# A change to a kernel

A Trainium2 kernel in raw Bass. Each change is traced through the code before it is run; then its result is given, and at the end why.

## The inputs

From the reference program:

~~~python
D_MODEL = 2048
BATCH = 1
SEQ = 256
DEPTH = 2
HEAD_DIM = 128
MIX_WIDTH = 2048
Q_BLOCK = 128
ROPE_THETA = 10000.0
EPS = 1e-6
MASKED = -1e30
FORCED = 1e9
NSA_HEADS = 8
NSA_KV_GROUPS = 2
NSA_CMP_LEN = 32
NSA_CMP_STRIDE = 16
NSA_CMP_HIDDEN = 256
NSA_SEL_LEN = 64
NSA_SEL_TOPN = 16
NSA_WINDOW = 512
DIFF_HEADS = 4
DIFF_QK_DIM = 64
DIFF_V_DIM = 128
DSA_HEADS = 12
DSA_KV_HEADS = 4
IDX_HEADS = 16
IDX_DIM = 64
DSA_TOPK_MAX = 256
MEM_HEADS = 4
MEM_LEN = 256
EVEN_SPLITS = (
    NSA_HEADS * HEAD_DIM,
    6 * NSA_KV_GROUPS * HEAD_DIM,
    NSA_HEADS * 3,
    NSA_HEADS * HEAD_DIM,
    DIFF_HEADS * 2 * DIFF_QK_DIM,
    DIFF_HEADS * 2 * DIFF_QK_DIM,
    DIFF_HEADS * DIFF_V_DIM,
    DIFF_HEADS * DIFF_V_DIM,
    MEM_HEADS * HEAD_DIM,
    MEM_HEADS * HEAD_DIM,
)
EVEN_IN = sum(EVEN_SPLITS)
ODD_IN = sum(ODD_SPLITS)
DEPTH_2 = 1
POOL_WIDTH = 1024
POOL_WINDOWS = (2, 4, 8, 16)
POOL_GROUPS = len(POOL_WINDOWS)
POOL_GROUP = POOL_WIDTH // POOL_GROUPS
def setup_inputs(seed=0):
    out = dict(first_inputs(seed))
    for name, value in second_inputs(seed + 1).items():
        if name != "x":
            out[name + "_2"] = value
    return out
def setup_inputs(seed=0):
    import zlib
    import numpy as np
    out = dict(_drawn_inputs(seed))
    spreads = {}
    factors = {'norm_gain': 3.049,
     'mem_norm_gain': 8.0,
     'mem_qk_gain': 8.0,
     'nsa_qk_gain': 8.0,
     'diff_qk_gain': 5.539,
     'diff_lambda': 7.103,
     'diff_subln_gain': 6.381,
     'dsa_qk_gain': 8.0,
     'g_mix_2': 4.806,
     'g_cross_2': 8.0,
     'g_mem_2': 8.0,
     'g_ffn_2': 64.0,
     'g_final_2': 7.839}
    for name, (base, spread) in spreads.items():
        noise = np.random.default_rng([zlib.crc32(name.encode()), seed]).standard_normal(out[name].shape)
        drawn = base * np.exp(spread * noise) if base else spread * noise
        out[name] = __import__('jax').numpy.asarray(drawn.astype(out[name].dtype))
    for name, factor in factors.items():
        out[name] = (out[name] * factor).astype(out[name].dtype)
    return out
~~~

## The kernel

This version passes the check below. Parts that the changes do not touch are left out, as marked.

~~~python
import math
from contextlib import ExitStack
import concourse.bass as bass
from concourse import mybir
import numpy as np
F32 = mybir.dt.float32
F32R = mybir.dt.float32r
BF16 = mybir.dt.bfloat16
I32 = mybir.dt.int32
U32 = mybir.dt.uint32
ALU = mybir.AluOpType
ACT = mybir.ActivationFunctionType
AX = mybir.AxisListType.X
P = 128
D = 2048
S = 256
NT = S // P
KC = D // P
DH = 128
EPS = 1e-6
# ... lines 21 to 26 stand in the diff
E1 = 128
EA_KV, EA_G, EA_Z, EB, EM, EVEN_IN = 1024, 2560, 2584, 3608, 5656, 6680
OI, OZ, OM, ODD_IN = 2560, 3664, 5200, 6224
def tables():
    f = np.float32
    out = {}
    out["ident"] = np.eye(P, dtype=f)
    t = np.arange(S)
    def rot(pos, half, theta):
        inv = (f(theta) ** (-np.arange(half, dtype=f) / f(half))).astype(f)
        ang = pos.astype(f)[:, None] * inv[None, :]
        c, s = np.cos(ang), np.sin(ang)
        return np.concatenate([c, c, -s, s], axis=1).astype(f)
# ... lines 40 to 68 left out
class Item:
    def __init__(self, src, shape):
        self.src, self.shape = src, shape
        self.size = int(np.prod(shape))
def build(nc, A, out):
    with ExitStack() as ctx:
        build_in(nc, A, out, ctx)
def build_in(nc, A, out, ctx):
    def sb(name, shape, dt=F32):
        return ctx.enter_context(nc.sbuf_tensor(name, shape, dt))
    def sem(name):
        return ctx.enter_context(nc.semaphore(name))
    ps = ctx.enter_context(nc.psum_tensor("ps", [P, 8, 512], F32))
    sb("to_2048", [P, 480])
# ... lines 83 to 91 stand in the diff
    work = sb("work", [P, WORK])
    ident = sb("ident", [P, P])
    identb = sb("identb", [P, P], BF16)
    causal = sb("causal", [P, NT, S], BF16)
    mask2 = sb("mask2", [P, NT, S], BF16)
    gains = sb("gains", [P, 7, KC])
    small = sb("small", [P, 256])
    def W(off, *shape):
        n = int(np.prod(shape))
        assert off + n <= WORK, (off, shape)
        v = work[:, off:off + n]
        if len(shape) == 2:
            v = v.rearrange("p (a b) -> p a b", a=shape[0])
# ... lines 105 to 108 left out
    hi_done = sem("hi_done")
    lo_done = sem("lo_done")
    item_used = sem("item_used")
    evac_act = sem("evac_act")
    evac_dve = sem("evac_dve")
# ... lines 114 to 116 left out
    norm_r = sem("norm_r")
# ... lines 118 to 190 left out
    class Gemm:
        def __init__(self, w, c0, c1, dst, step=COLS, order=(0, 1, 2, 3)):
# ... lines 193 to 196 left out
            self.act0, self.dve0 = evacs[-1]
            self.adds = dst is None
            for c in range(c0, c1, step):
# ... lines 200 to 202 left out
                for j in order if c == c0 else range(4):
                    at = 4 * KC // 4 * P * c + j * P * 4 * n
                    items.append(Item(w[at:at + P * 4 * n].rearrange("(p x) -> p x", p=P), (4, n)))
    class OutGemm:
        def __init__(self, w, parts, columns):
            self.first, self.parts = len(items) // 4, parts
            self.act0, self.dve0 = evacs[-1]
            self.steps = [[(j, c, j == part[0], j == part[-1]) for c in cols for j in part]
                          for part, cols in zip(parts, columns)]
            for j, c, _, _ in self.steps[0] + self.steps[1]:
                at = 4 * KC // 4 * P * COLS * c + j * P * 4 * COLS
                items.append(Item(w[at:at + P * 4 * COLS].rearrange("(p x) -> p x", p=P), (4, COLS)))
# ... lines 215 to 217 left out
    Y = W(0, NT, D)
# ... lines 219 to 223 left out
    B_PROJ = W(4096, NT, 2048)
    BQT, BKT = W(8192, 8, S), W(10240, 4, S)
    A_PROJ = W(11520, NT, 3608)
# ... lines 227 to 232 left out
    C_PROJ = W(4096, NT, 5200)
# ... lines 234 to 238 left out
    g_memkv = [None, None]
    g_m = [None, None]
    g_out = [None, None]
    g_memkv[0] = Gemm(part("mem_w_kv", 0), 0, 1024, ("split2", MKV, MV[0]))
    g_memkv[1] = Gemm(part("mem_w_kv", 1), 0, 1024, ("split2", MKV1, MV1))
    g_m[0] = Gemm(part("even_w", EM), 0, EVEN_IN - EM, M_PROJ)
    g_akv = Gemm(part("even_w", EA_KV), 0, EA_G - EA_KV, A_PROJ[:, :, EA_KV:EA_G])
    g_b = Gemm(part("even_w", EB), 0, EM - EB, B_PROJ)
# ... lines 247 to 250 left out
    for j in range(2):
        for q in range(4):
            items.append(Item(A["cmp_w1"][j, q], (8, CMP_HID)))
    g_gz = Gemm(part("even_w", EA_G), 0, EB - EA_G, A_PROJ[:, :, EA_G:EB], STEP_GZ)
    g_out[0] = OutGemm(part("w_out", 0), ((2, 3), (0, 1)), ((0, 1, 2, 3), (2, 3, 0, 1)))
    g_m[1] = Gemm(part("odd_w", OM), 0, ODD_IN - OM, M_PROJ, order=(2, 3, 0, 1))
    g_ci = Gemm(part("odd_w", OI), 0, OZ - OI, C_PROJ[:, :, OI:OZ], STEP_CI)
    g_c = Gemm(part("odd_w", 0), 0, OI, C_PROJ)
    g_cz = Gemm(part("odd_w", OZ), 0, OM - OZ, C_PROJ[:, :, OZ:OM])
# ... lines 260 to 314 left out
    def row_turn(src, gain, quarters=(0, 1, 2, 3), shift=0):
        blocks = []
        for k in [4 * q + e for q in quarters for e in (0, 2)]:
            blocks.append(([src[:, t, (k + i - shift) * P:(k + i - shift + 1) * P] for i in range(2) for t in range(NT)],
                           [(hT_hi[:, k + i], hT_lo[:, k + i], (i * S, (i + 1) * S),
# ... lines 320 to 364 left out
    plan["raw"] = head_turn(heads_of(A_PROJ, EA_KV, 4), RAWT)
# ... lines 366 to 384 left out
    ROPE_C = W(23952, 256)
    VIS = W(24208, NT, 16)
    CH = W(23440, 2, CMP_HID)
# ... lines 388 to 464 left out
    PQT = W(0, KC, S)
# ... lines 466 to 485 left out
    gsm = sb("gsm", [P, 4, P])
    LAM = W(11264, 4, 64)
    GFIN = W(16384, D)
    XG = W(4096, NT, 1024)
    posi = sb("posi", [P, NT], I32)
    inv2 = sb("inv2", [P, 16])
    block = ctx.enter_context(nc.Block())
    @block.sync
    def _(sp):
        for c, landing in ((0, mem_half), (D // 2, mem_in)):
            for t in range(NT):
                sp.dma_start(Y[:, t, c:c + D // 2], A["mem"][t * P:(t + 1) * P, c:c + D // 2]).then_inc(landing, 16)
        for n in range(n_static):
            it = items[n]
            if n == 0:
                sp.wait_ge(mem_half, 32)
# ... lines 502 to 508 stand in the diff
                for t in range(NT):
                    sp.dma_start(x[:, t], A["x"][0, t * P:(t + 1) * P]).then_inc(x_in, 16)
        uu = A["w_u_t"]
        vv = A["w_v_2"][0].rearrange("(r c) d -> c r d", c=E1)
        for n, (what, q) in enumerate(order):
# ... lines 514 to 520 stand in the diff
            sp.wait_ge(dve_out, t + 1)
            sp.dma_start(out[0, t * P:(t + 1) * P, 1024:2048], x[:, t, 1024:2048]).then_inc(out_done, 16)
    AT_MK_ROOTS, AT_MK_HEADS, AT_MK_TURN = 2, 3, 5
    AT_MEM_ROOTS, AT_MEM_HEADS, AT_MEM_TURN, AT_MEM = 2, 3, 4, 6
    AT_RAW, AT_K, AT_K_ROOTS, AT_K_HEADS = 13, 17, 19, 20
    AT_B_SQUARES, AT_B_ROOTS, AT_B_HEADS, AT_B_TURN, AT_B, AT_BLK = 24, 26, 27, 31, 35, 36
    AT_AQ, AT_AQ_ROOTS, AT_AQ_HEADS = 40, 42, 43
    AT_CH, AT_SUB, AT_SUB_ROOTS, AT_SUB_HEADS, AT_KCN, AT_ROWS = 47, 48, 49, 50, 49, 52
    AT_CMP, AT_CMP_ROOTS, AT_CMP_HEADS, AT_KCT, AT_GATES, AT_QK = 51, 52, 53, 56, 58, 57
    AT_DQ_TURN, AT_DILATED = 1, 5
    AT_C_SILU = 44
    AT_ANGLES, AT_POOL, AT_POOLED, AT_DQ, AT_DK = 6, 10, 14, 18, 26
    AT_ROPE, AT_TURN, AT_SCORES, AT_SQUARES, AT_C_KEYS, AT_ROOTS, AT_HEADS = 13, 17, 21, 26, 30, 36, 37
    class Steps:
# ... lines 535 to 551 left out
        def begin(self, g):
            self.slot, self.base = -1, g if isinstance(g, int) else 4 * g.first
# ... lines 554 to 574 left out
        def side(self, program, n):
            if program is not None:
                self.slot = n - self.base
# ... lines 578 to 583 left out
    def _(pe):
# ... lines 585 to 606 left out
            next(steps)
            turns[name][1] += 1
        def gemm(g, side=None, turned=None, turning=None):
            n_full = sum(w == g.step for w in g.widths)
            def group(i, q, width, turned=None, turning=None, order=(0, 1, 2, 3)):
                par = (g.first + q) % 2
                for j in range(4):
                    if turned:
                        pe.wait_ge(turn_dve, turn_counts[plan[turned].first + 2 * j + 2][1])
                    pe.wait_ge(lo_done, 4 * i + (4 * g.first + j + 1))
                    n = 4 * g.first + j
                    for k in range(4):
                        c = 4 * order[j] + k
# ... lines 620 to 627 stand in the diff
                    mm.then_inc(item_used, 1)
                    if turned and j == 0:
                        turn_pair(turned)
                    if turning and j in turning[1]:
                        turn_pair(turning[0])
                    if side is not None:
                        st.side(side, 4 * (g.first + i) + j)
            def emptied(i):
                if not isinstance(i, int) or g.dve0 + i - 1 > 0:
                    if not g.adds:
                        pe.wait_ge(evac_act, i + (g.act0 - 1))
                    pe.wait_ge(evac_dve, i + (g.dve0 - 1))
            pairs = n_full // 2 if n_full >= 4 and side is None and not turned and not turning else 0
# ... lines 641 to 655 left out
        def out_part(g, p, rows=None, ahead=0, turning=None, side=None):
            first, sum0, steps = g.part(p)
            for _ in range(ahead):
                turn_pair(rows)
            n_sum = sum0
            for m, (j, c, begins, ends) in enumerate(steps):
                n = first + m
                if begins:
                    pe.wait_ge(evac_act, g.act0 - (n_sum == 0))
                    pe.wait_ge(evac_dve, g.dve0 + n_sum - 1)
                if rows:
                    pe.wait_ge(turn_dve, turn_counts[plan[rows].first + 2 * g.parts[p].index(j) + 2][1])
                if g is g_out2 and p == 0:
                    pe.wait_ge(mix_lo, 4 * j + 4)
                pe.wait_ge(lo_done, n + 1)
                for k in range(4):
# ... lines 672 to 678 stand in the diff
                mm.then_inc(item_used, 1)
                n_sum += ends
                if ahead and m == 0 and len(g.parts[p]) > ahead:
                    turn_pair(rows)
                if turning and m in turning[1]:
                    turn_pair(turning[0])
                st.side(side, n)
        def turn(T):
            for _ in turn_steps(T):
                pass
        def turn_steps(T):
            for b, (srcs, outs) in enumerate(T.blocks):
                n = T.first + b
# ... lines 692 to 771 left out
        def cross_side():
            yield
            pe.wait_ge(evac_act, g_xk.act0 + 1)
# ... lines 775 to 783 left out
        def attended(T):
            pe.wait_ge(o_used, T.first + len(T.units))
        def qk_phases():
            for _ in range(3):
                st.meet()
        def cmp_gemm(side):
            for j in range(2):
                pe.wait_ge(evac_act, cmp_act0 - 1 + j)
                pe.wait_ge(evac_dve, cmp_dve0 - 1 + j)
                for q in range(4):
                    n = 4 * cmp_first + 4 * j + q
                    pe.wait_ge(lo_done, n + 1)
                    pe.wait_ge(blk_lo, 4 * j + q + 1)
# ... lines 797 to 804 stand in the diff
                        mm = pe.matmul(o, lo, wh, start=False, stop=last)
                    mm.then_inc(item_used, 1)
                    st.side(side, n)
        def first_side():
            yield from memory_side(0)
            yield from st.until(AT_RAW)
            pe.wait_ge(evac_act, g_akv.act0 + 1)
            pe.wait_ge(evac_dve, g_akv.dve0 + 1)
            attended(plan["am0"])
            yield from turn_steps(plan["raw"])
            yield from st.until(AT_B_TURN + 1)
            st.take()
            yield from turn_steps(plan["bq"])
# ... lines 818 to 823 left out
            pe.wait_ge(evac_act, cmp_act0 + 2)
# ... lines 825 to 908 left out
        gemm(g_memkv[0], turned="mem0")
        gemm(g_memkv[1], turning=("x0", (0, 1, 2)))
        side = keys_side()
        st.begin(g_m[0])
        gemm(g_m[0], side, turned="x0")
        st.rest(side)
        side = first_side()
        st.begin(g_akv)
        gemm(g_akv, side)
        gemm(g_b, side)
        gemm(g_aq, side)
        cmp_gemm(side)
        gemm(g_gz, side, turning=("y0a", (2, 3)))
# ... lines 922 to 928 left out
        gemm(g_m[1], turned="x1")
# ... lines 930 to 933 left out
        gemm(g_cz, side, turning=("y1a", (3,)))
# ... lines 935 to 966 left out
        st.meet()
        turn(plan["xq"])
        st.meet()
        attend(plan["ax"])
        st.meet()
        turn(plan["y3"])
        st.meet()
        for j in range(4):
            n = 4 * co_first + j
            pe.wait_ge(lo_done, n + 1)
            for t in range(NT):
                o = ps[:, 2 * (j % 2) + t, :]
                if j >= 2 and t == 0:
# ... lines 980 to 986 stand in the diff
            mm.then_inc(item_used, 1)
        def scaled_pair(q):
            pe.wait_ge(rows_act, q + 1)
            pe.wait_ge(rows_dve, q + 1)
            turn_pair("x4")
        pe.wait_ge(evac_dve, co_dve0 + 4)
        scaled_pair(0)
        scaled_pair(1)
        def key_scores(g):
            if g == 0:
                turned(plan["sk"])
            pe.wait_ge(evac_act, pq_act0 + g + 1)
            pe.wait_ge(evac_dve, pq_dve0 + g + 1)
# ... lines 1000 to 1008 left out
        for g in range(4):
            if g >= 2:
                pe.wait_ge(evac_act, pq_act0 + g - 1)
                pe.wait_ge(evac_dve, pq_dve0 + g - 1)
            for j in range(4):
                n = 4 * (pq_first + g) + j
                pe.wait_ge(lo_done, n + 1)
                if g == 0:
                    pe.wait_ge(turn_dve, turn_counts[plan["x4"].first + 2 * j + 2][1])
                for k in range(4):
                    for c in range(4):
                        o = ps[:, 2 * (g % 2) + c // 2, (c % 2) * S:(c % 2 + 1) * S]
                        a = k * 512 + c * P
# ... lines 1022 to 1032 stand in the diff
                    scaled_pair(j + 2)
                if g == 0 and j == 2:
                    turn(plan["sk"])
                if j == 2 and g > 0:
                    key_scores(g - 1)
        key_scores(3)
        st.meet()
        def activations(i, s, q):
            pe.wait_ge(lo_done, 4 * i + (u_first[q] + s + 1))
            if q > 0:
# ... lines 1043 to 1060 stand in the diff
            mm.then_inc(item_used, 1)
        def dense(i, s):
            n = s + 1
            b = s % 2
            pe.wait_ge(rows_ready, 4 * i + n)
            pe.wait_ge(hot_ready, 4 * i + n)
            pe.wait_ge(kept, 4 * i + n)
            for k in range(TG):
                o = ps[:, 2 + 2 * b + k // 4, (k % 4) * E1:(k % 4 + 1) * E1]
                for n in range(3):
                    mm = pe.matmul(o, hot_r[:, b, k // 2, :, k % 2], hot_g[:, b, k // 2, n, :, k % 2],
                                   start=n == 0, stop=n == 2)
            mm.then_inc(gate_ready, 1)
        def outputs(i, s, q, first, last):
            pe.wait_ge(lo_done, 4 * i + (v_first[q] + s + 1))
            pe.wait_ge(c_lo_done, 4 * i + (c_first[q] + s + 1))
            fresh = range(8) if q == 0 else range(2) if q <= LASTU else ()
            ends = range(2) if q < LASTU else range(8) if q > LASTU else ()
            for b in range(8):
# ... lines 1080 to 1086 stand in the diff
                if last and b < 7 and b in ends:
                    mm.then_inc(bank_done, 1)
            mm.then_inc(item_used, 1)
        LOOPS = QTR // RAW
        with pe.Fori(0, LOOPS) as i:
            for s in range(RAW):
                activations(i, s, 0)
        st.take()
        turn(plan["keys"])
        pe.drain().then_inc(gate_ready, 2)
        with pe.Fori(0, LOOPS) as i:
            for s in range(RAW):
                activations(i, s, 1)
# ... lines 1100 to 1136 left out
    ROPE = ROPE_A
    ROPE64 = W(23440, NT, 128)
    ROPE_IN = W(14496, NT, 256)
    ROPE64_IN = W(21632, NT, 128)
    @block.scalar
    def _(act):
        st = Steps(act, act_step)
        late = [0]
        sqs = [0]
        norms = [0]
        def load(dst, src):
            act.dma_start(dst, src).then_inc(late_in, 16)
            late[0] += 16
# ... lines 1150 to 1159 stand in the diff
                n = deferred.pop() + 2
                split(n // 4, n % 4, items[n].size if n < n_static else 2048)
        def ahead(n, last=False):
            settle()
            if last:
                deferred.append(n)
                return
            n += 2
            split(n // 4, n % 4, items[n].size if n < n_static else 2048)
        turns = {}
        def turn_pair(name):
            if name not in turns:
                turns[name] = turn_steps(plan[name])
            next(turns[name])
        def gemm(g, side=None, turned=None, turning=None, rows=None):
            def evac(i):
                if g.adds:
                    return
                act.wait_ge(item_used, 4 * (g.first + i) + 4)
                par, w = (g.first + i) % 2, g.widths[i]
                dst = g.dst[1 + i][:, 0, 0:w] if isinstance(g.dst, tuple) else g.dst[:, 0, i * g.step:i * g.step + w]
                act.wait_ge(norm_r, norms[0])
                act.activation(dst, ps[:, 2 * par, 0:w], ACT.Copy, scale=sm(NR)).then_inc(evac_act, 1)
# ... lines 1183 to 1221 left out
        def turn_steps(T):
            for b, (srcs, outs) in enumerate(T.blocks):
                n = T.first + b
                if T.split:
                    act.wait_ge(turn_ready, n + 1)
                    for hi, lo, (c0, c1), gain in outs:
                        act.activation(hi, ps[:, 4 + n % 4, c0:c1], ACT.Copy,
                                       scale=1.0 if gain is None else gain).then_inc(turn_act, 1)
                elif n % 2 == 0:
                    act.wait_ge(turn_ready, n + 1)
                    for dst, (r0, r1), (c0, c1), scale in outs:
# ... lines 1233 to 1235 left out
                        act.activation(dst, src, ACT.Copy, scale=scale or 1.0).then_inc(turn_act, 1)
# ... lines 1237 to 1241 left out
        def attend_steps(T):
            N = len(T.units)
            lag = 2 if T.aside and T.rework else 1
            for r in range(N + lag):
# ... lines 1246 to 1256 left out
                if r >= lag:
# ... lines 1258 to 1264 left out
                    act.activation(PTB[:, n % 2, 0:m], ps[:, pt, 0:m * P].rearrange("p (m q) -> p m q", m=m),
                                   ACT.Copy).then_inc(pt_ready, 1)
# ... lines 1267 to 1285 left out
                load(dst, src)
            tot = sum(j[1] for j in jobs)
            act.activation(sm(SS, tot), sm(SS, tot), ACT.Sqrt)
            if mid:
                mid()
            loaded()
            st.meet()
            if end:
                end()
            st.meet()
        def silu(ap):
            act.activation(ap, ap, ACT.Silu)
        def gain_rows(pairs):
# ... lines 1299 to 1304 stand in the diff
            yield from st.pair_at(AT_MK_ROOTS)
            tot = sum(j[1] for j in J_mk)
            act.activation(sm(SS, tot), sm(SS, tot), ACT.Sqrt)
            yield from st.pair_at(AT_MK_HEADS)
            yield from st.pair_at(AT_MK_TURN)
            yield from st.until(AT_MK_TURN + 1)
            yield from turn_steps(plan["mk0"])
            yield from turn_steps(plan["mk1"])
        def cross_side():
            yield
# ... lines 1315 to 1320 stand in the diff
            tot = sum(j[1] for j in J_mq)
            act.activation(sm(SS, tot), sm(SS, tot), ACT.Sqrt)
            if l == 0:
                for kept, src in ((mk_kept, MK1), (mv_kept, MV1)):
                    act.dma_start(kept, src).then_inc(kv_out, 16)
                gain_rows([(0, A["diff_qk_gain"][0, 0]), (1, A["diff_qk_gain"][0, 1]), (2, A["nsa_qk_gain"][0, 2])])
                load(LAM.rearrange("p a b -> p (a b)"),
                     A["diff_lambda"][0].rearrange("a b -> (a b)").partition_broadcast(P))
                load(ROPE64, A["rope64"])
                load(ROPE_A, A["rope128"])
                load(PET, A["pe_t"])
                load(W2, A["cmp_w2"])
                load(ROPE_C, A["rope_cmp"])
# ... lines 1334 to 1340 left out
            yield from st.until(AT_MEM_TURN + 1)
            yield from turn_steps(plan[f"mq{l}"])
            yield from st.until(AT_MEM)
            yield from attend_steps(plan[f"am{l}"])
        def block(m):
            if m >= 2:
                act.wait_ge(item_used, 4 * cmp_first + m - 1)
            act.activation(c_hi[:, m % 2], WINDOWS[:, m // 4, m % 4 * S:(m % 4 + 1) * S], ACT.Copy).then_inc(blk_hi, 1)
        def first_side():
            yield from memory_side(0)
            act.wait_ge(kv_out, 32)
            yield from st.until(AT_RAW)
            yield from turn_steps(plan["raw"])
# ... lines 1354 to 1359 stand in the diff
            yield from st.pair_at(AT_K_ROOTS)
            tot = sum(j[1] for j in J_ak)
# ... lines 1362 to 1367 stand in the diff
            yield from st.pair_at(AT_B_ROOTS)
            tot = sum(j[1] for j in J_b)
            act.activation(sm(SS, tot), sm(SS, tot), ACT.Sqrt)
            gain_rows([(2, A["diff_subln_gain"][0])])
            yield from st.pair_at(AT_B_HEADS)
            act.activation(sm(LAMC, 2), sm(LAMC + 2, 2), ACT.Exp)
            yield from st.until(AT_B_TURN - 1)
            yield from st.pair_at(AT_B_TURN)
            gain_rows([(j, A["nsa_qk_gain"][0, j]) for j in range(2)])
            block(0)
            block(1)
            yield from st.until(AT_B_TURN + 1)
            yield from turn_steps(plan["bq"])
# ... lines 1381 to 1387 left out
            for m in range(2, 8):
                block(m)
                next(steps)
                if st.slot == AT_AQ:
                    act.wait_ge(evac_act, g_aq.act0 + 2)
# ... lines 1393 to 1422 left out
            yield from st.pair_at(AT_CMP)
            yield from squares(J_cmp)
            yield from st.until(AT_CMP_ROOTS - 1)
            yield from st.pair_at(AT_CMP_ROOTS)
            act.activation(sm(SS, 2), sm(SS, 2), ACT.Sqrt)
            for g in range(2):
                for r in range(4):
                    act.dma_start(VBD[64 * g + 16 * r:64 * g + 16 * r + N_CMP, r * P:(r + 1) * P], VCR[0:N_CMP, g]
                                  ).then_inc(vbd_in, 16)
            yield from st.pair_at(AT_CMP_HEADS)
            yield from st.until(AT_KCT)
            yield from turn_steps(plan["kct"])
            yield from st.until(AT_QK)
# ... lines 1436 to 1441 stand in the diff
        def compressed(r):
            if r == 2:
                act.wait_ge(comp_soft, 1)
                act.activation(PC, PC, ACT.Exp).then_inc(comp_exp, 1)
            if r == 6:
                act.wait_ge(comp_mm, 2)
                act.activation(PCT, ps[:, 3, 0:2 * P].rearrange("p (t k) -> p t k", t=NT), ACT.Copy
                               ).then_inc(comp_turned, 1)
        def dilated_side():
            yield from st.until(AT_DQ_TURN - 1)
            yield from turn_steps(plan["dq"])
            yield from turn_steps(plan["dk"])
            yield from st.until(AT_DILATED - 1)
            yield from st.meet_at(AT_DILATED)
            yield from attend_steps(plan["ad"])
        def pool_side():
# ... lines 1458 to 1465 left out
            for b in range(2):
                act.activation(MIXT[:, 2 * b:2 * b + 2], ps[:, 4 + b, :].rearrange("p (a t) -> p a t", a=2), ACT.Copy)
# ... lines 1468 to 1474 left out
        def index_side():
# ... lines 1476 to 1485 left out
            for v in range(16):
# ... lines 1487 to 1490 left out
                if v % 2 == 1 and st.slot == AT_SQUARES - 1:
                    yield from st.pair_at(AT_SQUARES)
                    act.wait_ge(evac_act, g_c.act0 + 3)
                    act.wait_ge(evac_dve, g_c.dve0 + 3)
                    sums = squares(J_c, SQ_C)
                elif v % 2 == 1:
                    if st.slot in (AT_SQUARES, AT_SQUARES + 1):
                        next(sums)
                    yield
            yield from st.until(AT_C_KEYS)
            load(ROPE_IN, A["rope128"])
            act.wait_ge(evac_act, g_c.act0 + 4)
            act.wait_ge(evac_dve, g_c.dve0 + 4)
            yield from sums
            loaded()
            yield from st.until(AT_ROOTS - 1)
            yield from st.pair_at(AT_ROOTS)
            tot = sum(j[1] for j in J_c)
# ... lines 1509 to 1514 stand in the diff
                yield
        load(ident[:], A["ident"])
        load(gains[:], A["gains"])
        gain_rows([(3, A["mem_qk_gain"][0, 0]), (1, A["mem_qk_gain"][0, 1]), (2, A["mem_qk_gain"][1, 1])])
        loaded()
        st.meet()
        act.dma_start(W(SCR, NT, S), A["causal"]).then_inc(const_in, 16)
        act.dma_start(W(SCR + 1024, P), A["ident"]).then_inc(const_in, 16)
        act.activation(sm(144), sm(145), ACT.Copy)
        turn_pair("mem0")
        turn_pair("mem0")
        split(0, 0, 2048)
        turn_pair("mem0")
        deferred.append(-1)
        gemm(g_memkv[0], turned="mem0", rows=Y)
        gemm(g_memkv[1], turning=("x0", (0, 1, 2)))
        side = keys_side()
        st.begin(g_m[0])
        gemm(g_m[0], side, turned="x0", rows=x)
        st.rest(side)
        side = first_side()
        st.begin(g_akv)
        gemm(g_akv, side)
        gemm(g_b, side)
        gemm(g_aq, side)
        def hidden(j):
            act.wait_ge(item_used, 4 * cmp_first + 4 * j + 4)
            act.activation(CH[0:32, j], ps[0:32, 2 * ((cmp_first + j) % 2), 0:CMP_HID], ACT.Silu).then_inc(evac_act, 1)
# ... lines 1543 to 1549 left out
        gemm(g_gz, side, turning=("y0a", (2, 3)))
# ... lines 1551 to 1561 left out
        gemm(g_m[1], turned="x1", rows=x)
# ... lines 1563 to 1566 left out
        gemm(g_cz, side, turning=("y1a", (3,)))
# ... lines 1568 to 1587 left out
        for c in range(8):
            act.wait_ge(mix_ready, c // 2 + 1)
            act.activation(hT_hi[:, c], ps[:, 4 + c // 2, (c % 2) * S:(c % 2 + 1) * S], ACT.Copy,
# ... lines 1591 to 1629 left out
        def scale_rows(q):
            act.activation(Y[:, 0, q * 512:(q + 1) * 512], x[:, 0, q * 512:(q + 1) * 512], ACT.Copy, scale=sm(NR)
# ... lines 1632 to 1638 left out
        def pq_evac(g):
            act.wait_ge(item_used, 4 * (pq_first + g) + 4)
            act.activation(PQT[:, 4 * g:4 * g + 2], ps[:, 2 * (g % 2), :].rearrange("p (a t) -> p a t", a=2),
                           ACT.Copy).then_inc(evac_act, 1)
        def take_scores(g):
            act.wait_ge(key_ready, 2 * g + 1)
            act.activation(SC[:, 0, 4 * g:4 * g + 4], ps[:, 4 + 2 * g % 4, :].rearrange("p (a t) -> p a t", a=4),
                           ACT.Copy).then_inc(key_act, 1)
# ... lines 1647 to 1661 left out
        def activate(i, s, q):
# ... lines 1663 to 1667 left out
            act.wait_ge(item_used, 4 * i + (u_first[q] + s + 1))
# ... lines 1669 to 1671 left out
        def keep(i, s):
            act.wait_ge(gate_used, 4 * i + (s + 3))
            act.wait_ge(gates_out[s % 2], 32 * i + 16 * (s // 2 + 1))
            act.activation(STAGE[:, s % 2].rearrange("p (e t) -> p e t", t=TG),
                           ps[:, 2 + 2 * (s % 2):4 + 2 * (s % 2), :].rearrange("p a (t e) -> p e (a t)", t=TG // 2)[:, QTR:E1],
                           ACT.Copy).then_inc(kept, 1)
# ... lines 1678 to 1701 left out
        def high(i, s, q):
            if not isinstance(i, int) or 4 * i + s >= 2 or q > LASTU:
                act.wait_ge(item_used, 4 * i + (v_first[q] + s - 1))
            act.activation(c_hi[:, s % 2], CTS[q % 2][:, bass.ds(4 * i + s, 1)].rearrange("p a t -> p (a t)"),
                           ACT.Copy).then_inc(c_hi_done, 1)
# ... lines 1707 to 1719 left out
        for q in range(PARTS):
            def v_step(i, s, last):
                if not (last and s == 3):
# ... lines 1723 to 1725 left out
                if not (last and (s >= 2 and q == PARTS - 1 or s == 3 and q != LASTU)):
# ... lines 1727 to 1763 left out
        for t in range(NT):
            act.wait_ge(fin_r, t + 1)
            act.wait_ge(fin_mul, 2 * t + 2)
            act.activation(x[:, t, 0:1024], XG[:, t], ACT.Copy, scale=sm(136 + t)).then_inc(act_out, 1)
# ... lines 1768 to 1771 left out
    def _(pool):
        pool.wait_ge(fin_in, 16)
        for t in range(NT):
            for b in range(4 * t, 4 * t + 2):
                pool.wait_ge(fin_add, b + 1)
                piece = slice((b % 4) * 512, (b % 4 + 1) * 512)
                pool.tensor_tensor(XG[:, t, piece], x[:, t, piece], GFIN[:, piece], ALU.mult).then_inc(fin_mul, 1)
    @block.vector
    def _(dve):
        st = Steps(dve, dve_step)
        done = st.done
        sqs = [0]
        reworked = [0]
# ... lines 1785 to 1791 stand in the diff
            if deferred:
                n = deferred.pop() + 2
                split(n // 4, n % 4, items[n].size if n < n_static else 2048)
        def ahead(n, last=False):
            settle()
            if last:
                deferred.append(n)
                return
            n += 2
            split(n // 4, n % 4, items[n].size if n < n_static else 2048)
        turns = {}
        def turn_pair(name):
            if name not in turns:
                turns[name] = turn_steps(plan[name])
            next(turns[name])
        def gemm(g, side=None, turned=None, turning=None, normed=False):
            def evac(i):
                dve.wait_ge(item_used, 4 * (g.first + i) + 4)
# ... lines 1810 to 1814 left out
                else:
                    dst = g.dst[1 + i][:, 1, 0:w] if isinstance(g.dst, tuple) else g.dst[:, 1, i * g.step:i * g.step + w]
# ... lines 1817 to 1832 left out
        def out_part(g, p, rows=None, fore=0, turning=None, side=None):
            first, sum0, steps = g.part(p)
            n_sum = sum0
            def evac(m):
                dve.wait_ge(item_used, first + m + 1)
                for t in range(NT):
                    xs = x[:, t, steps[m][1] * COLS:(steps[m][1] + 1) * COLS]
# ... lines 1840 to 1855 left out
        def norm_part(slot, short):
            if slot == (1 if short else 3):
                norms[0] += 1
                dve.wait_ge(norm_sum, 2 * norms[0])
                dve.tensor_scalar(sm(NSUM, 2), sm(NSUM, 2), 1.0 / D, EPS, ALU.mult, ALU.add).then_inc(norm_var, 1)
# ... lines 1861 to 1971 left out
        def qk_steps(jobs, mid, rope_table, at=None, off0=0, scratch=(SQ, TA, TB_, TAB)):
# ... lines 1973 to 2003 left out
            for k, ((src, n, dh, g, scale, rope, where), o) in enumerate(zip(jobs, offs)):
# ... lines 2005 to 2007 left out
                if rope:
                    if table_of != (g, where == "cmp"):
# ... lines 2010 to 2012 left out
                        base = rope_table if dh == DH else ROPE64
                        if where == "cmp":
                            tab, base = W(table, 1, 2 * dh), ROPE_C.unsqueeze(1)
# ... lines 2016 to 2018 left out
                        dve.tensor_tensor(tab[:, :, 0:dh], base[:, :, 0:dh], bb(gb), ALU.mult)
                        dve.tensor_tensor(tab[:, :, dh:dh + half], base[:, :, dh:dh + half], bb(gb[:, half:dh]),
                                          ALU.mult)
                        done(dve.tensor_tensor(tab[:, :, dh + half:2 * dh], base[:, :, dh + half:2 * dh],
# ... lines 2023 to 2081 left out
        def first_side():
# ... lines 2083 to 2085 left out
            yield from turn_steps(plan["raw"])
            raw_turn = plan["raw"]
# ... lines 2088 to 2317 left out
        gemm(g_memkv[0], turned="mem0", normed=True)
# ... lines 2319 to 2321 left out
        gemm(g_memkv[1], turning=("x0", (0, 1, 2)))
        side = keys_side()
        st.begin(g_m[0])
        gemm(g_m[0], side, turned="x0", normed=True)
        st.rest(side)
        side = first_side()
        st.begin(g_akv)
        gemm(g_akv, side)
        gemm(g_b, side)
# ... lines 2331 to 2334 left out
        gemm(g_gz, side, turning=("y0a", (2, 3)))
# ... lines 2336 to 2344 left out
        gemm(g_m[1], turned="x1", normed=True)
# ... lines 2346 to 2349 left out
        gemm(g_cz, side, turning=("y1a", (3,)))
# ... lines 2351 to 2365 left out
        for c in range(8):
            dve.wait_ge(mix_hi, c - c % 2 + 2)
            dve.scalar_tensor_tensor(out=hT_lo[:, c], in0=ps[:, 4 + c // 2, (c % 2) * S:(c % 2 + 1) * S],
                                     scalar=sm(176 + c), in1=hT_hi[:, c].bitcast(F32), op0=ALU.mult,
# ... lines 2370 to 2389 left out
        for j in range(4):
            ahead(4 * co_first + j, j == 3)
            dve.wait_ge(item_used, 4 * co_first + j + 1)
# ... lines 2393 to 2399 left out
        dve.tensor_scalar(sm(NSUM, 2), sm(NSUM, 2), 1.0 / D, EPS, ALU.mult, ALU.add).then_inc(norm_var, 1)
# ... lines 2401 to 2412 left out
        def pq_evac(g):
            dve.wait_ge(item_used, 4 * (pq_first + g) + 4)
# ... lines 2415 to 2545 left out
        def add_halves(i, s, q):
            dve.wait_ge(item_used, 4 * i + (u_first[q] + s + 1))
            dve.tensor_reduce(CTS[q % 2][:, bass.ds(4 * i + s, 1)].rearrange("p a t -> p (a t)"),
                              ps[:, s % 2, :].rearrange("p (n t) -> p t n", n=2), AX, ALU.add).then_inc(sums_done, 1)
        def weave():
            def step(i, s, last=False):
                if not (last and s == RAW - 1):
# ... lines 2553 to 2562 left out
        def u_part(q):
            def step(i, s, last=False):
                if not (last and s == RAW - 1):
# ... lines 2566 to 2569 left out
                elif not isinstance(i, int) or i > 0:
# ... lines 2571 to 2592 left out
        for q in range(PARTS):
# ... lines 2594 to 2597 left out
            def v_step(i, s, last):
                if not (last and s == 3):
# ... lines 2600 to 2602 left out
                if not (last and (s >= 2 and q == PARTS - 1 or s == 3 and q != LASTU)):
# ... lines 2604 to 2625 left out
            def bank_ends(b):
                if b < 7:
                    dve.wait_ge(bank_done, 2 * min(q, LASTU) + b + 1)
                else:
                    dve.wait_ge(item_used, v_first[q] + QTR)
# ... lines 2631 to 2638 left out
        def variance(t):
            dve.wait_ge(fin_sum, 4 * t + 4)
            done(dve.tensor_reduce(sm(136 + t), sm(128 + 4 * t, 4), AX, ALU.add))
            dve.tensor_scalar(sm(136 + t), sm(136 + t), 1.0 / D, EPS, ALU.mult, ALU.add).then_inc(fin_var, 1)
# ... lines 2643 to 2662 left out
def kernel(**inputs):
# ... lines 2664 to 2669 left out
    a["gains"] = c(np.concatenate(rows).reshape(7, KC, P).transpose(2, 0, 1))
# ... lines 2671 to 2676 left out
    def cut(w, step=COLS):
        rows, width = w.shape
        out_ = []
        for c0 in range(0, width, step):
# ... lines 2681 to 2688 left out
    for c0, c1, step in ((EM, EVEN_IN, COLS), (EB, EM, COLS), (EA_KV, EA_G, COLS), (0, EA_KV, COLS), (EA_G, EB, STEP_GZ)):
        a[f"even_w.{c0}"] = cut(w[:, c0:c1], step)
    w = a.pop("odd_w_in")[0]
    for c0, c1, step in ((OM, ODD_IN, COLS), (OI, OZ, STEP_CI), (0, OI, COLS), (OZ, OM, COLS)):
# ... lines 2693 to 2697 left out
    a["cmp_w1"] = c(a.pop("nsa_cmp_w1")[0].reshape(2, 4, 8, P, CMP_HID).transpose(0, 1, 3, 2, 4)).reshape(2, 4, P, 2048)
    a["w_u_t"] = c(a.pop("w_u_2")[0].reshape(E1, E1, KC, P).transpose(1, 3, 2, 0)).reshape(E1, P, KC * E1)
# ... lines 2700 to 2706 left out
    o = nc.dram_tensor("out_0", (1, S, D), F32, kind="ExternalOutput").ap()
# ... lines 2708 to 2710 left out
~~~

## The check

Each version is built for the chip and then run in the instruction-level simulator with its race detector on. The run must end, and the outputs must be finite and agree with the reference within bounds. A version can fail by a data race, a semaphore race, a deadlock, NaN or inf, wrong values, a read of memory that it has not written, or a refusal by the build. The simulator fills memory that was never written with NaN and refuses most reads of bytes that still belong to an earlier tile. The race detector takes semaphore waits and drains, with what follows from them, as order. Queue order serves between TensorE's matmuls and transposes, except in the row-tile case below; on another engine it does not order a compute instruction's write after an earlier compute instruction's read, whatever the distance. It also counts as data races, when nothing orders them, two engines on one PSUM bank and 32-partition quadrant, reads included; two matmuls from different row tiles of one tiling mode into one bank and quadrant; and two Pool instructions in which different Q7 cores both read or both write the same 16 partitions, the cores being counted from each operand's start partition. A wait on an engine's compute instruction covers its earlier compute instructions. Most reads of SBUF or PSUM bytes last written under another tensor's name are refused, padding included.

## Change 1, to the kernel above

~~~diff
--- before.py
+++ after.py
@@ -21,6 +21,7 @@
 MASKED = -1e30
 TAKEN = -3e38
 RAW = 4
+RAW_AT = 4096 + 4 * (NT * D + KC * 2 * S)
 COLS = 512
 STEP_GZ, STEP_CI = 352, 368
 N_CMP, CMP_STRIDE, CMP_LEN, CMP_HID = 15, 16, 32, 256
@@ -83,9 +84,9 @@
     x = sb("x", [P, NT, D])
     hT = sb("hT", [P, KC, 2, S], F32R)
     hT_hi, hT_lo = hT[:, :, 0], hT[:, :, 1]
-    raw = sb("raw", [P, RAW, 2048])
-    w_hi = sb("w_hi", [P, 2, 2048], F32R)
-    w_lo = sb("w_lo", [P, 2, 2048], F32R)
+    w_lo = sb("w_lo", [P, RAW, 2048], F32R)
+    w_hi = sb("w_hi", [P, RAW, 2048], F32R)
+    raw = nc.alloc_sbuf_tensor_at("raw", [P, RAW, 2048], F32, offset=RAW_AT)
     c_hi = sb("c_hi", [P, 2, S], F32R)
     c_lo = sb("c_lo", [P, 2, S], F32R)
     WORK = 24928
@@ -502,7 +503,7 @@
             if n == 2:
                 sp.wait_ge(mem_in, 32)
             if n >= RAW:
-                sp.wait_ge(lo_done, n - RAW + 1)
+                sp.wait_ge(item_used, n - RAW + 1)
             dst = raw[:, n % RAW, 0:it.size]
             sp.dma_start(dst, it.src).then_inc(landed[n % RAW], 16)
             if n == RAW - 1:
@@ -514,7 +515,7 @@
             base, src = n_static + QTR * n, uu if what == "U" else vv
             with sp.Fori(0, QTR // RAW) as i:
                 for s in range(RAW):
-                    sp.wait_ge(lo_done, 4 * i + (base + s - RAW + 1))
+                    sp.wait_ge(item_used, 4 * i + (base + s - RAW + 1))
                     sp.dma_start(raw[:, s], src[bass.ds(4 * i + (q * QTR + s), 1)].rearrange("a p c -> p (a c)")
                                  ).then_inc(landed[s], 16)
         for t in range(NT):
@@ -620,8 +621,8 @@
                         for t in range(NT):
                             o = ps[:, 2 * par + t, 0:width]
                             hi, lo = hT_hi[:, c, t * P:(t + 1) * P], hT_lo[:, c, t * P:(t + 1) * P]
-                            wh = w_hi[:, j % 2, k * width:(k + 1) * width]
-                            wl = w_lo[:, j % 2, k * width:(k + 1) * width]
+                            wh = w_hi[:, j, k * width:(k + 1) * width]
+                            wl = w_lo[:, j, k * width:(k + 1) * width]
                             pe.matmul(o, hi, wh, start=(j + k == 0), stop=False)
                             pe.matmul(o, hi, wl, start=False, stop=False)
                             mm = pe.matmul(o, lo, wh, start=False, stop=(j == 3 and k == 3))
@@ -672,7 +673,7 @@
                     for t in range(NT):
                         o = ps[:, 2 * ((g.first + n_sum) % 2) + t, :]
                         hi, lo = hT_hi[:, 4 * j + k, t * P:(t + 1) * P], hT_lo[:, 4 * j + k, t * P:(t + 1) * P]
-                        wh, wl = w_hi[:, n % 2, k * COLS:(k + 1) * COLS], w_lo[:, n % 2, k * COLS:(k + 1) * COLS]
+                        wh, wl = w_hi[:, n % RAW, k * COLS:(k + 1) * COLS], w_lo[:, n % RAW, k * COLS:(k + 1) * COLS]
                         pe.matmul(o, hi, wh, start=begins and k == 0, stop=False)
                         pe.matmul(o, hi, wl, start=False, stop=False)
                         mm = pe.matmul(o, lo, wh, start=False, stop=ends and k == 3)
@@ -797,8 +798,8 @@
                     for l in range(8):
                         o = ps[0:32, 2 * ((cmp_first + j) % 2), 0:CMP_HID]
                         hi, lo = c_hi[:, q % 2, l * 32:l * 32 + 32], c_lo[:, q % 2, l * 32:l * 32 + 32]
-                        wh = w_hi[:, n % 2, l * CMP_HID:(l + 1) * CMP_HID]
-                        wl = w_lo[:, n % 2, l * CMP_HID:(l + 1) * CMP_HID]
+                        wh = w_hi[:, n % RAW, l * CMP_HID:(l + 1) * CMP_HID]
+                        wl = w_lo[:, n % RAW, l * CMP_HID:(l + 1) * CMP_HID]
                         first, last = q + l == 0, q == 3 and l == 7
                         pe.matmul(o, hi, wh, start=first, stop=False)
                         pe.matmul(o, hi, wl, start=False, stop=False)
@@ -980,7 +981,7 @@
                     pe.wait_ge(evac_dve, co_dve0 + j - 1)
                 for k in range(4):
                     hi, lo = hT_hi[:, k, t * P:(t + 1) * P], hT_lo[:, k, t * P:(t + 1) * P]
-                    wh, wl = w_hi[:, n % 2, k * 512:(k + 1) * 512], w_lo[:, n % 2, k * 512:(k + 1) * 512]
+                    wh, wl = w_hi[:, n % RAW, k * 512:(k + 1) * 512], w_lo[:, n % RAW, k * 512:(k + 1) * 512]
                     pe.matmul(o, hi, wh, start=(k == 0), stop=False)
                     pe.matmul(o, hi, wl, start=False, stop=False)
                     mm = pe.matmul(o, lo, wh, start=False, stop=(k == 3))
@@ -1022,11 +1023,11 @@
                         first = j + k == 0 and c % 2 == 0
                         last = j == 3 and k == 3
                         kc = 4 * j + k
-                        pe.matmul(o, w_hi[:, n % 2, a:a + P], hT_hi[:, kc], start=first, stop=False,
+                        pe.matmul(o, w_hi[:, n % RAW, a:a + P], hT_hi[:, kc], start=first, stop=False,
                                   skip_group_check=True)
-                        pe.matmul(o, w_hi[:, n % 2, a:a + P], hT_lo[:, kc], start=False, stop=False,
+                        pe.matmul(o, w_hi[:, n % RAW, a:a + P], hT_lo[:, kc], start=False, stop=False,
                                   skip_group_check=True)
-                        mm = pe.matmul(o, w_lo[:, n % 2, a:a + P], hT_hi[:, kc], start=False, stop=last,
+                        mm = pe.matmul(o, w_lo[:, n % RAW, a:a + P], hT_hi[:, kc], start=False, stop=last,
                                        skip_group_check=True)
                 mm.then_inc(item_used, 1)
                 if g == 0 and j < 2:
@@ -1043,18 +1044,18 @@
                 pe.wait_ge(sums_done, 4 * i + ((q - 1) * QTR + s + 1))
                 for k0 in range(0, KC, 2):
                     for k in (k0, k0 + 1):
-                        pe.matmul(ps[:, s % 2, :], w_hi[:, s % 2, k * P:(k + 1) * P],
+                        pe.matmul(ps[:, s % 2, :], w_hi[:, s, k * P:(k + 1) * P],
                                   hT[:, k].rearrange("p n t -> p (n t)"), start=(k == 0), stop=False,
                                   skip_group_check=True)
                     for k in (k0, k0 + 1):
-                        mm = pe.matmul(ps[:, s % 2, 0:S], w_lo[:, s % 2, k * P:(k + 1) * P], hT_hi[:, k], start=False,
+                        mm = pe.matmul(ps[:, s % 2, 0:S], w_lo[:, s, k * P:(k + 1) * P], hT_hi[:, k], start=False,
                                        stop=(k == KC - 1), skip_group_check=True)
                 mm.then_inc(item_used, 1)
                 return
             pe.wait_ge(gelu_done, 4 * i + (s + 1))
             o = ps[:, s % 2, 0:S]
             for k in range(KC):
-                wh, wl = w_hi[:, s % 2, k * P:(k + 1) * P], w_lo[:, s % 2, k * P:(k + 1) * P]
+                wh, wl = w_hi[:, s, k * P:(k + 1) * P], w_lo[:, s, k * P:(k + 1) * P]
                 pe.matmul(o, wh, hT_hi[:, k], start=(k == 0), stop=False)
                 pe.matmul(o, wh, hT_lo[:, k], start=False, stop=False)
                 mm = pe.matmul(o, wl, hT_hi[:, k], start=False, stop=(k == KC - 1))
@@ -1080,7 +1081,7 @@
                 t, n = b // 4, b % 4
                 o = ps[:, b, :]
                 ch, cl = c_hi[:, s % 2, t * P:(t + 1) * P], c_lo[:, s % 2, t * P:(t + 1) * P]
-                wh, wl = w_hi[:, s % 2, n * 512:(n + 1) * 512], w_lo[:, s % 2, n * 512:(n + 1) * 512]
+                wh, wl = w_hi[:, s, n * 512:(n + 1) * 512], w_lo[:, s, n * 512:(n + 1) * 512]
                 pe.matmul(o, ch, wh, start=first and b in fresh, stop=False, skip_group_check=True)
                 pe.matmul(o, ch, wl, start=False, stop=False, skip_group_check=True)
                 mm = pe.matmul(o, cl, wh, start=False, stop=last and b in ends, skip_group_check=True)
@@ -1150,10 +1151,8 @@
         def loaded():
             act.wait_ge(late_in, late[0])
         def split(q, s, size):
-            if not isinstance(q, int) or 4 * q + s >= 2:
-                act.wait_ge(item_used, 4 * q + (s - 1))
             act.wait_ge(landed[s], 16 * q + 16)
-            act.activation(w_hi[:, s % 2, 0:size], raw[:, s, 0:size], ACT.Copy).then_inc(hi_done, 1)
+            act.activation(w_hi[:, s, 0:size], raw[:, s, 0:size], ACT.Copy).then_inc(hi_done, 1)
         deferred = []
         def settle():
             if deferred:
@@ -1299,6 +1298,7 @@
             for slot, ap in pairs:
                 load(gsm[:, slot, 0:ap.shape[-1]], ap.partition_broadcast(P))
         def keys_side():
+            act.wait_ge(evac_act, g_memkv[1].act0 + 2)
             act.wait_ge(evac_dve, g_memkv[1].dve0 + 2)
             yield from squares(J_mk)
             yield from st.until(AT_MK_ROOTS - 1)
@@ -1315,6 +1315,7 @@
             yield from turn_steps(plan["xk"])
         def memory_side(l):
             loaded()
+            act.wait_ge(evac_act, g_m[l].act0 + 2)
             act.wait_ge(evac_dve, g_m[l].dve0 + 2)
             yield from squares(J_mq)
             yield from st.pair_at(AT_MEM_ROOTS)
@@ -1354,6 +1355,7 @@
             loaded()
             yield from st.until(AT_K - 1)
             yield from st.pair_at(AT_K)
+            act.wait_ge(evac_act, g_akv.act0 + 3)
             act.wait_ge(evac_dve, g_akv.dve0 + 3)
             yield from squares(J_ak)
             yield from st.until(AT_K_ROOTS - 1)
@@ -1362,6 +1364,7 @@
             act.activation(sm(SS, tot), sm(SS, tot), ACT.Sqrt)
             yield from st.pair_at(AT_K_HEADS)
             yield from st.until(AT_B_SQUARES)
+            act.wait_ge(evac_act, g_b.act0 + 2)
             act.wait_ge(evac_dve, g_b.dve0 + 2)
             yield from squares(J_b)
             yield from st.until(AT_B_ROOTS - 1)
@@ -1436,6 +1439,7 @@
             yield from turn_steps(plan["aq"])
             yield from turn_steps(plan["ak"])
             yield from st.until(AT_GATES)
+            act.wait_ge(evac_act, g_gz.act0 + 3)
             act.wait_ge(evac_dve, g_gz.dve0 + 3)
             act.activation(GATE, A_PROJ[:, :, EA_G:EA_Z], ACT.Sigmoid)
             silu(A_PROJ[:, :, EA_Z:EB])
@@ -1509,6 +1513,7 @@
             act.activation(sm(SS, tot), sm(SS, tot), ACT.Sqrt)
             yield from st.pair_at(AT_HEADS)
             yield from st.until(AT_C_SILU)
+            act.wait_ge(evac_act, g_cz.act0 + 3)
             act.wait_ge(evac_dve, g_cz.dve0 + 3)
             for t in range(NT):
                 silu(C_PROJ[:, t, 3664:5200])
@@ -1785,7 +1790,7 @@
         norms = [0]
         def split(q, s, size):
             dve.wait_ge(hi_done, 4 * q + (s + 1))
-            dve.tensor_tensor(w_lo[:, s % 2, 0:size], raw[:, s, 0:size], w_hi[:, s % 2, 0:size].bitcast(F32),
+            dve.tensor_tensor(w_lo[:, s, 0:size], raw[:, s, 0:size], w_hi[:, s, 0:size].bitcast(F32),
                               ALU.subtract).then_inc(lo_done, 1)
         deferred = []
         def settle():
~~~

### Trace

1. The hunks, in order.
 - `RAW_AT` is a new constant.
 - SBUF: `w_lo` and `w_hi` grow from 2 to 4 slots. `raw` becomes a tensor placed at `RAW_AT`.
 - SP, static items and the `Fori` items: the wait before a landing DMA moves from `lo_done` to `item_used`, same counts.
 - PE: `group`, `out_part`, `cmp_gemm`, the four-item loop, the `pq` loop, `activations` and `outputs` index slots by `j`, `n % RAW` or `s` instead of modulo 2.
 - ACT `split`: the `item_used` wait goes and the slot becomes `s`.
 - ACT sides: six added waits on `evac_act` (memkv, m, akv, b, gz, cz).
 - DVE `split`: the slot becomes `s`.

2. Space. Before: `raw` 4·2048·4 = 32768 bytes, `w_hi` and `w_lo` 16384 each, 65536 in all. After: `w_lo` 32768 and `w_hi` 32768, again 65536. `raw` lies over them, so `c_hi` and everything later keep their addresses, provided that the placed tensor does not advance the allocator. The code around `alloc_sbuf_tensor_at` is not printed.

3. Where does `raw` lie? `NT * D` = 2·2048 = 4096 elements and `KC * 2 * S` = 16·2·256 = 8192, so `RAW_AT` = 4096 + 4·12288 = 53248. `x` takes 16384 bytes and `hT` 32768, so `w_lo` starts 49152 bytes after `x`. `raw` equals `w_lo` slot for slot exactly if `x` starts at byte 4096. The tensor before `x` is `sb("to_2048", [P, 480])`, 1920 bytes. It ends on a 2048 boundary if the allocator stood 128 bytes past one. A start at 128 would give 2048 and shift `raw` by 512 elements; a start at 2176 would give 4096. The allocator's starting byte is not printed. The constant is written as 4096 beside a tensor named for 2048, which reads as a measured address with the name meaning a boundary. This stays the open point. The following steps take `raw[s]` as the bytes of `w_lo[s]`.

4. Can the landing DMA overwrite a slot in use? For n = 4, SP waits `item_used` ≥ 1, so item 0's matmuls have completed. Those matmuls waited `lo_done` ≥ 1, which covers DVE's read of `raw[0]` and `w_hi[0]`; that waited `hi_done` ≥ 1, which covers ACT's read. For n = 9, slot 1, the wait is 6, so items 0 to 5 are used, and item 5 held slot 1. In the loop with i = 0, s = 0 the wait is `base - 3`, so item `base - 4` is used. In the last trip the same difference of 4 holds. PE increments `item_used` once per item in every printed consumer, as DVE increments `lo_done` once per `split`. Closed.

5. Who writes each name before its read? DMA writes `raw[s]`. ACT reads `raw` and writes `w_hi[:, s, 0:size]`. DVE reads `raw` and writes `w_lo[:, s, 0:size]` over the same bytes, after which PE reads `w_lo`, last written under that name. The next DMA makes the bytes `raw` again. With a 352-wide step, size is 4·352 = 1408 and PE reads at most element 4·352, so no tail is read. No refused read arises.

6. Is the in-place subtract sound? Its output has the start, step and 4-byte element size of `in0`. The Trainium skill's VectorE page gives fp32 `tensor_tensor` only the 1× mode, so no second half is written ahead of its read. Its overlap warning concerns two-port modes of single-source ops. ACT's read of `raw` precedes through `hi_done`. Closed.

7. ACT's `split` lost its wait. May `w_hi[s]` be written while PE reads it? For item 6, slot 2, ACT waits `landed[2]` ≥ 32. That DMA was issued after `item_used` ≥ 3, so item 2, the last reader of slot 2, is finished. Items 0 to 3 need no earlier reader. `landed[s]` cannot count two transfers at once, since the next one waits until the item is used. Closed by the DMA's wait.

8. Do the slots agree? `first = len(items) // 4` and `Gemm` adds four items per step, so item 4·(first + i) + j has slot j. `out_part`, `cmp_gemm`, the four-item loop and the `pq` loop use n modulo 4. The U and V phases use s from 0 to 3, the same s as `landed[s]` and `raw[:, s]`. Agreement depends on `n_static` and `QTR` being multiples of 4, which the existing `landed[n % RAW]` beside `landed[s]` also requires; the definitions are left out.

9. Deadlock? `ahead(n)` splits item n + 2, whose DMA needs item n - 2 used. PE can finish item n - 2 because its split was issued two calls before that one. At n = 0, items 0 to 3 land without an `item_used` wait. At the V phase's start the same distance holds. The old ACT wait, `item_used` ≥ N - 1 for item N, was stricter than the DMA's N - 3. No cycle appears.

10. What else did the removed ACT wait order? `item_used` ≥ N - 1 covered PE's item N - 2, hence `hi_done` for it and ACT's own earlier instructions. The chain survives through `landed`, but reaches back only to item N - 4. Reads by ACT of ACT's fresh evacuations may therefore be exposed: `squares(J_mk)`, `squares(J_mq)`, `squares(J_ak)`, `squares(J_b)`, GATE with A's `silu`, and C's `silu`. Each has an added wait. J_c already has `act.wait_ge(evac_act, g_c.act0 + 4)`, and the aq reads have `g_aq.act0 + 2`.

11. Are those thresholds reachable? memkv: 1024/512 = 2 evacuations. m: 1024/512 = 2. akv: 1536/512 = 3, waited at slot 17 after items 0 to 11. b: 2 of 4, waited at slot 24, when b's items 12 to 23 of the side's count are past. gz: 1024 columns by 352, so 3, at slot 60 after items 44 to 55. cz: 1536/512 = 3, at slot 44 after 12 + 20 + 12 items. `act0` is the count before the group, as PE's `emptied` uses it (group i needs `act0 + i - 1`). ACT has issued each evacuation earlier in its own order, on the slot counts; the issuing loop itself is left out. No self-block is shown.

12. ACT writes to `hT_hi` after PE reads: turns wait `turn_ready`, a PE increment that covers earlier matmuls. `block(m)` and `high` keep their own `item_used` waits for `c_hi`. Any ACT scratch reuse inside `squares` lies in left-out lines and cannot be decided.

13. Weighing. The riskiest new access is the DMA into `raw`, over bytes that PE reads as `w_lo`; `sp.wait_ge(item_used, n - RAW + 1)` closes it. The residual doubts are the unseen start address of `x`, where a mismatch would give clobbered slots or a race, and an unprinted same-engine dependence on ACT. No printed line shows a fault, so the forecast is a pass.

Verdict before the run: it passes the check (chance of passing: 70 in 100).

### Result

The version passed the check. It also gave the right result on a Trainium2 chip.

## Why change 1 passed

A near version failed with a data race:

~~~text
RaceCondition: Single-core race (core 0)
READ(work) without proper synchronization with prior op WRITE(work) which is Activation instruction #479, but this READ is only synchronized with Activation instructions through #478.
Prior Instruction I-12671 : ACT Activation wait:S[norm_r]>=3 out=[dt.float32@work_set+8784:[[24928, 128], [1, 512]]] in=[dt.float32@ps_set:[[4096, 128], [1, 512]], 0, dt.float32@small_set+190:[[256, 128], [1, 1]], 0] func=ActivationFunctionType.Copy  update:S[evac_act]++1
[cut]
~~~

From that version to this one:

~~~diff
--- before.py
+++ after.py
@@ -1299,4 +1299,5 @@
                 load(gsm[:, slot, 0:ap.shape[-1]], ap.partition_broadcast(P))
         def keys_side():
+            act.wait_ge(evac_act, g_memkv[1].act0 + 2)
             act.wait_ge(evac_dve, g_memkv[1].dve0 + 2)
             yield from squares(J_mk)
@@ -1315,4 +1316,5 @@
         def memory_side(l):
             loaded()
+            act.wait_ge(evac_act, g_m[l].act0 + 2)
             act.wait_ge(evac_dve, g_m[l].dve0 + 2)
             yield from squares(J_mq)
@@ -1354,4 +1356,5 @@
             yield from st.until(AT_K - 1)
             yield from st.pair_at(AT_K)
+            act.wait_ge(evac_act, g_akv.act0 + 3)
             act.wait_ge(evac_dve, g_akv.dve0 + 3)
             yield from squares(J_ak)
@@ -1362,4 +1365,5 @@
             yield from st.pair_at(AT_K_HEADS)
             yield from st.until(AT_B_SQUARES)
+            act.wait_ge(evac_act, g_b.act0 + 2)
             act.wait_ge(evac_dve, g_b.dve0 + 2)
             yield from squares(J_b)
@@ -1436,4 +1440,5 @@
             yield from turn_steps(plan["ak"])
             yield from st.until(AT_GATES)
+            act.wait_ge(evac_act, g_gz.act0 + 3)
             act.wait_ge(evac_dve, g_gz.dve0 + 3)
             act.activation(GATE, A_PROJ[:, :, EA_G:EA_Z], ACT.Sigmoid)
@@ -1509,4 +1514,5 @@
             yield from st.pair_at(AT_HEADS)
             yield from st.until(AT_C_SILU)
+            act.wait_ge(evac_act, g_cz.act0 + 3)
             act.wait_ge(evac_dve, g_cz.dve0 + 3)
             for t in range(NT):
~~~

The place that could most easily break is ACT reading its own evacuation. The removed lines in ACT `split`, `act.wait_ge(item_used, 4 * q + (s - 1))`, ordered ACT's earlier work as a side effect: item N-2 used implies all that PE had waited for before it, here the `turn_dve` wait for `y1a`, behind `turn_act`, which covers the ACT instructions up to the `y1a` turn, the last evacuation of `g_cz` among them. With only `landed[s]`, whose DMA waits `item_used` at N-3, the chain ends at item N-4.

The near version's message shows the loss. Its write goes to `work` at 8784 with 512 columns and raises `evac_act`. `C_PROJ` starts at 4096 and `OZ` is 3664, so 4096 + 3664 + 2·512 = 8784, the last of `g_cz`'s three evacuations. The message does not name the reader; it is likely `silu(C_PROJ[:, t, 3664:5200])` for t = 0. The neighbouring `act.wait_ge(evac_dve, g_cz.dve0 + 3)` covers only DVE's half.

`act.wait_ge(evac_act, g_cz.act0 + 3)` closes it. The deciding rule, from the check and the message, is that ACT's queue order does not make its own write visible; the VectorE skill page also reports a stale ScalarE accumulator output without a semaphore.

The in-place landing holds because SP now waits `item_used` before reusing a slot.

The trace in hindsight. Step 10 decided it: it listed C's `silu` among the reads that the removed wait may expose, and the message's address falls in that range. Step 11 has a false number: "gz: 1024 columns by 352"; `EB` minus `EA_G` is 3608 - 2560 = 1048, cut as 352, 352 and 344, still three evacuations. The pass settles step 3's doubt about where `raw` lies, as far as results and the checker go, and step 11's doubt about self-blocking. Steps 2, 3, 8, 11 and 12 leaned on left-out lines: the allocator, `n_static` and `QTR`, the issuing loop, and the scratch in `squares`. The near version lacks all six added waits; no version with only one of them removed is shown.

To carry over. When a wait for buffer reuse is removed from an engine, check which of that engine's reads of its own earlier writes it also ordered, and that each is still ordered by a wait or an explicit drain reaching the last such write.
